# A change to a kernel

A Trainium2 kernel in raw Bass. Each change is traced through the code before it is run; then its result is given, and at the end why.

## The inputs

From the reference program:

~~~python
D_MODEL = 1024
BATCH = 1
SEQ = 256
DEPTH = 2
N_EVEN = (DEPTH + 1) // 2
N_ODD = DEPTH // 2
MLSTM_HEADS = 4
MLSTM_HEAD_DIM = 128
MLSTM_W = MLSTM_HEADS * MLSTM_HEAD_DIM
MLSTM_CHUNK = 128
CONV_K = 4
NSA_HEADS = 8
NSA_GROUPS = 2
NSA_HPG = NSA_HEADS // NSA_GROUPS
NSA_HEAD_DIM = 64
NSA_W = NSA_HEADS * NSA_HEAD_DIM
NSA_KV_W = NSA_GROUPS * NSA_HEAD_DIM
CMP_LEN = 32
CMP_STRIDE = 16
CMP_HIDDEN = 128
SEL_BLOCK = 64
SEL_TOPK = 16
WINDOW = 512
Q_BLOCK = 128
ROPE_THETA = 500000.0
ROPE_DIM = NSA_HEAD_DIM // 4
EVEN_MIX_W = MLSTM_W + NSA_W
MLSTM_SPLITS = (MLSTM_W,) * 5 + (MLSTM_HEADS, MLSTM_HEADS)
NSA_SPLITS = (NSA_W,) + (NSA_KV_W,) * 6 + (3 * NSA_HEADS, NSA_W)
MLSTM_COLS = sum(MLSTM_SPLITS)
NSA_COLS = sum(NSA_SPLITS)
EVEN_IN_COLS = MLSTM_COLS + NSA_COLS
HGRN_HEADS = 8
HGRN_HEAD_DIM = 128
HGRN_W = HGRN_HEADS * HGRN_HEAD_DIM
HGRN_CHUNK = 64
ODD_IN_COLS = 4 * HGRN_W
EPS = 1e-6
NEG = -1e30
DEPTH_2 = 1
N_META = 16
BLOCK = 128
HEAD_DIM = 64
D_FF = 2816
def setup_inputs(seed=0):
    out = dict(first_inputs(seed))
    for name, value in second_inputs(seed + 1).items():
        if name != "x":
            out[name + "_2"] = value
    return out
def setup_inputs(seed=0):
    import zlib
    import numpy as np
    out = dict(_drawn_inputs(seed))
    spreads = {}
    factors = {'mlstm_conv_b': 8.0,
     'mlstm_head_norm': 8.0,
     'nsa_q_norm': 8.0,
     'nsa_k_norm': 8.0,
     'cmp_k_pos': 8.0,
     'cmp_v_pos': 3.322,
     'hgrn_head_norm': 4.989,
     'ffn1_norm_2': 7.26,
     'mix_norm_2': 4.452,
     'rwkv_w_up_2': 4.806,
     'rwkv_k_k_2': 200.0,
     'rwkv_k_a_2': 3.846,
     'rwkv_lnx_w_2': 195.586,
     'rwkv_lnx_b_2': 194.794,
     'ffn2_norm_2': 27.916,
     'final_norm_2': 22.902}
    for name, (base, spread) in spreads.items():
        noise = np.random.default_rng([zlib.crc32(name.encode()), seed]).standard_normal(out[name].shape)
        drawn = base * np.exp(spread * noise) if base else spread * noise
        out[name] = __import__('jax').numpy.asarray(drawn.astype(out[name].dtype))
    for name, factor in factors.items():
        out[name] = (out[name] * factor).astype(out[name].dtype)
    return out
~~~

## The kernel

This version passes the check below. Parts that the changes do not touch are left out, as marked.

~~~python
from contextlib import ExitStack
import numpy as np
import concourse.bass as bass
from concourse import mybir
F32 = mybir.dt.float32
F32R = mybir.dt.float32r
BF16 = mybir.dt.bfloat16
U32 = mybir.dt.uint32
ALU = mybir.AluOpType
ACT = mybir.ActivationFunctionType
AX = mybir.AxisListType
P = 128
# ... lines 13 to 15 left out
TM = 16
# ... lines 17 to 23 left out
SLOTS = 4
LEVELS = (1, 2, 4, 8, 16, 32, 64)
# ... lines 26 to 32 left out
H_UNITS = 32
# ... lines 34 to 39 left out
U_EO = U_E + E_UNITS + C_UNITS
U_H = U_EO + KT
# ... lines 42 to 48 left out
E_OZ = (23,) + tuple(range(28, 35))
# ... lines 50 to 56 left out
H_F, H_Q, H_Z0, H_IV, H_Z1 = 0, 8, 16, 17, 25
H_OWNER = "v" * 32
# ... lines 59 to 65 stand in the diff
P_Z = {12: 0, 15: 1, 18: 2, 21: 3}
P_VT = {13: 0, 16: 1, 19: 2, 22: 3}
# ... lines 68 to 70 left out
G_HO = G_H + H_UNITS
# ... lines 72 to 85 left out
    at, out = 0, {}
# ... lines 87 to 90 left out
VEC, NVEC = _offsets([
# ... lines 92 to 104 left out
def constants():
# ... lines 106 to 151 left out
    lev = [((row // (2 * b) == col // (2 * b)) & (row % (2 * b) < b) & (col % (2 * b) >= b)) for b in LEVELS]
# ... lines 153 to 162 left out
def pack(i):
# ... lines 164 to 179 left out
    at = [0]
# ... lines 181 to 232 left out
    vec = np.zeros((P, NVEC), np.float32)
# ... lines 234 to 275 left out
    return {"stream": stream, "vec": vec, "row": row, "mat": mat, "cst": constants(),
            "x": np.ascontiguousarray(x_in, np.float32)}
ONCE = {
    "TensorE": (
# ... lines 280 to 290 stand in the diff
    return (0, 1, 2) if b < TM else (0, 1)
def level_count(li, g):
# ... lines 293 to 298 left out
def sums_up_to(tag):
    return sum(SUMMED[n] - 1 for n in NORMS[:NORMS.index(tag) + 1])
# ... lines 301 to 313 left out
def program(nc, stream, vec_d, row_d, mat_d, cst_d, x_d, out_d):
    with ExitStack() as ctx:
        def sb(name, shape, dt=F32, at=ctx):
            return at.enter_context(nc.sbuf_tensor(name, shape, dt))
        sems = {}
        def S(name):
            for engine, names in ONCE.items():
                if name in names:
                    name = engine + "_once"
            if name not in sems:
                sems[name] = ctx.enter_context(nc.semaphore(name))
            return sems[name]
        def once(name):
            for names in ONCE.values():
                if name in names:
                    return S(name), names.index(name) + 1
        ring = sb("ring", [P, SLOTS, KT * P])
        whi = sb("whi", [P, SLOTS, KT * P], F32R)
        wlo = sb("wlo", [P, SLOTS, KT * P], F32R)
# ... lines 333 to 338 stand in the diff
        own.close()
        fxH = sb("fxH", [P, KT, TT], F32R)
        fxL = sb("fxL", [P, KT, TT], F32R)
        sq = sb("sq", [P, KT, TT])
        vec = sb("vec", [P, NVEC])
# ... lines 344 to 362 left out
        th = sb("th", [P, 8, T], at=ev)
        flat_sq = sq[:].rearrange("p a b -> p (a b)")[:, 0:8 * T]
        oz = flat_sq.rearrange("p (a b) -> p a b", b=T)
# ... lines 366 to 368 left out
        rs = sb("rs", [P, 6, T], at=ev)
# ... lines 370 to 375 left out
        hm = sb("hm", [P, 4, T], at=ev)
# ... lines 377 to 395 left out
        hg = ExitStack()
# ... lines 397 to 399 left out
        hA = sb("hA", [P, 8, 2, P], at=hg)
        fK = sb("fK", [P, 8, T], at=hg)
        fQ = sb("fQ", [P, 8, T], at=hg)
        fZ = mixT[:, :, TM:TT]
        fC = flat_sq
# ... lines 405 to 411 stand in the diff
        ff = ExitStack()
# ... lines 413 to 474 left out
            def step(ins, sem=own):
                key = next((e for e, names in ONCE.items() if sem in names), sem)
                n[key] = n.get(key, 0) + 1
                assert key == sem or once(sem)[1] == n[key], sem
                ins.then_inc(S(sem), 1)
                eng.wait_ge(S(sem), n[key])
# ... lines 481 to 483 left out
        def _(sp):
            for k in range(0, KT, 2):
                sp.dma_start(xT[:, k:k + 2, :], x_d[:, k:k + 2, :]).then_inc(S(f"x_in{k // 2}"), 16)
            sp.dma_start(vec[:], vec_d).then_inc(S("early_in"), 16)
            sp.dma_start(cst[:, 0:2 * P], cst_d[:, 0:2 * P]).then_inc(S("early_in"), 16)
            for s in range(SLOTS):
                sp.dma_start(ring[:, s, :], stream[s]).then_inc(S(f"w_ready{s}"), 16)
            sp.dma_start(row[:], row_d.broadcast_to([P, NROW])).then_inc(S("consts_in"), 16)
# ... lines 492 to 495 left out
            with sp.Fori(1, rounds) as it:
                for s in range(SLOTS):
                    sp.wait_ge(S("w_split"), it * SLOTS + (s + 1 - SLOTS))
                    sp.dma_start(ring[:, s, :], stream[it * SLOTS + s]).then_inc(S(f"w_ready{s}"), 16)
            for u in range(rounds * SLOTS, N_UNITS):
                sp.wait_ge(S("w_split"), u - SLOTS + 1)
                sp.dma_start(ring[:, u % SLOTS, :], stream[u]).then_inc(S(f"w_ready{u % SLOTS}"), 16)
# ... lines 503 to 507 left out
        def _(pool):
            def low(s, u):
                pool.wait_ge(S("w_high"), u + 1)
                nc.gpsimd.tensor_tensor(wlo[:, s, :], ring[:, s, :], whi[:, s, :].bitcast(F32),
                                        ALU.subtract).then_inc(S("w_split"), 1)
            def lows(u0, u1):
                r0, r1 = -(-u0 // SLOTS), u1 // SLOTS
                for u in range(u0, r0 * SLOTS):
                    low(u % SLOTS, u)
                if r1 > r0:
                    with pool.Fori(r0, r1) as it:
                        for s in range(SLOTS):
                            low(s, it * SLOTS + s)
                for u in range(r1 * SLOTS, u1):
                    low(u % SLOTS, u)
            def decays(lev):
                b = (LEVELS + (P,))[lev - 1]
                n = 8 * T // (2 * b)
                cv = fC.rearrange("p (n w) -> p n w", w=2 * b)
# ... lines 527 to 538 stand in the diff
                pool.wait_ge(S("sb_out"), 4)
                for i in range(2):
                    nc.gpsimd.tensor_copy(rGI[:, i], one).then_inc(S("r_fill"), 1)
                for li in range(5):
# ... lines 543 to 546 left out
                        pool.wait_ge(S("r_x"), level_count(li - 2, len(groups_at(RW_LEVELS[li - 2])) - 1))
                    m = C("rlev", 6 * 64)[:, (li + 1) * 64:(li + 2) * 64]
# ... lines 549 to 560 stand in the diff
            pool.wait_ge(S("r_u"), 3)
            lows(U_PO, N_UNITS)
        @block.tensor
        def _(pe):
# ... lines 565 to 570 left out
            def weights(u):
                pe.wait_ge(S("w_split"), u + 1)
                return [w[:, u % SLOTS, :].rearrange("p (k n) -> p k n", n=P) for w in (whi, wlo)]
# ... lines 574 to 595 left out
            def token_pair(u, g, ready):
                pe.wait_ge(S("w_split"), u + 2)
# ... lines 598 to 610 left out
            def norm(tag, n):
                i = NORMS.index(tag)
# ... lines 613 to 622 left out
                if tag in ("norm1", "mix"):
                    filler(3)
            def even_in():
                ready = ("norm_h", 0)
                between = {4: (small_columns,), 6: (forget_sums,), 8: (gate_rows, doubled), 10: (queries_ss, compress),
                           11: (queries_rot,), 12: (hidden_rows,), 13: (second_layer,), 14: (kc_ss,), 16: (kc_rot,),
                           18: (compressed_scores,)}
                feature_pair(U_E, G_E, TM, ready)
                for j in range(2, E_UNITS):
                    if j in E_PAIRS:
                        token_pair(even_unit(j), G_E + j, ready)
# ... lines 634 to 659 left out
            def queries_ss():
                pe.wait_ge(*once("nqk_sq"))
# ... lines 662 to 666 left out
            def queries_rot():
# ... lines 668 to 693 left out
            def hidden_rows():
                pe.wait_ge(*once("gelu_ready"))
# ... lines 696 to 699 left out
            def second_layer():
                pe.wait_ge(*once("hx_f"))
# ... lines 702 to 706 left out
            def kc_ss():
                pe.wait_ge(*once("kc_sq"))
                mm(ps[:, 6, 256:256 + NCMP], C("blk"), kct[:, 1, :]).then_inc(S("kc_ss"), 1)
            def kc_rot():
                pe.wait_ge(*once("kc_n"))
                mm(ps[:, 6, 288:288 + NCMP], C("rot"), kct[:, 2, :]).then_inc(S("kc_rot"), 1)
            def forget_sums():
                pe.wait_ge(*once("logf"))
# ... lines 715 to 724 left out
            def mlstm_front(h):
                if h == 0:
                    pe.wait_ge(S("row_max"), 3)
                    pe.wait_ge(S("qk_ready"), 2)
# ... lines 729 to 739 left out
            def mlstm_back(h):
# ... lines 741 to 744 left out
                else:
                    pe.wait_ge(S("mlstm_h"), h)
# ... lines 747 to 752 left out
            def head_squares():
                pe.wait_ge(*once("mh_sq"))
                for h in range(4):
                    m = mm(ps[:, 4 + h, 0:T], C("ones"), rs[:, h, :])
                m.then_inc(S("mh_ss"), 1)
            def compressed_scores():
                pe.wait_ge(*once("kc_ready"))
# ... lines 760 to 766 left out
            def compressed_rows(qt):
                pe.wait_ge(*once("cmp_p"))
# ... lines 769 to 825 left out
            def project_halves():
                for h, half in enumerate(EO_HALVES):
                    for m in range(4):
                        wh, wl = weights(U_EO + 4 * h + m)
                        b = bank(G_EO + m) if h == 0 else (G_EO + m) % MM_BANKS
                        for i in range(2):
                            for n, k in enumerate(half):
                                pe.wait_ge(S("mix_split"), 4 * h + n + 1)
                                last = mm3(ps[:, b, i * T:(i + 1) * T], wh[:, 4 * i + n, :], wl[:, 4 * i + n, :],
                                           fxH[:, k, TM:TT], fxL[:, k, TM:TT], h == 0 and i == 0 and n == 0, h == 1 and n == 3)
                        last.then_inc(S("w_used"), 1)
                        if h == 0 and m == 0:
                            head_squares()
            def hgrn_in():
                ready = ("norm_h", KT)
                feature_pair(U_H, G_H, TM, ready)
                for j in range(2, H_UNITS):
                    if j in H_PAIRS:
                        token_pair(U_H + j, G_H + j, ready)
                    elif j - 1 not in H_PAIRS:
                        feature_tile(U_H + j, G_H + j, TM, ready)
                    if j in LEVEL_AT:
                        level(LEVEL_AT[j])
            def level(lev):
                q = qkl[:, lev % 2, :].rearrange("p (h t w) -> p h t w", h=8, t=2)
                pe.wait_ge(S("lev_qk"), 2 * lev + 2)
                if lev < 8:
                    for j in range(16):
# ... lines 854 to 856 left out
                        if lev and j % 4 == 0:
                            pe.wait_ge(S("lev_a"), 4 * (lev - 1) + j // 4 + 1)
# ... lines 859 to 868 left out
            def hgrn():
# ... lines 870 to 880 left out
                for j in range(4):
                    if j % 2 == 0:
                        pe.wait_ge(*once(("hg_sq", "hg_sq2")[j // 2]))
# ... lines 884 to 887 left out
            def ffn(tag, u0, g0, first, c0):
                d0 = drained("v", g0 - 1)
                xh, xl = acts(tag)
                def gate_up(it, f4):
                    for j in range(2 * f4, 2 * f4 + 2):
                        pe.wait_ge(S("w_split"), it * 8 + (u0 + j + 1))
# ... lines 894 to 1215 left out
        def _(act):
            step, act_n = in_order(act, "act_step")
            def func(out, in_, f, sem="act_step", **kw):
                step(nc.scalar.activation(out, in_, f, **kw), sem)
            LOG_EXP = "natural_log_exp_and_others"
            EXP_TANH = "exp_and_others"
            def square(tag, k, c0, n):
                if tag in LATE:
                    act.wait_ge(S("resid_x"), LATE.index(tag) * KT + k + 1)
# ... lines 1225 to 1231 left out
            def norm(tag, n):
                act.wait_ge(S("norm_ss"), NORMS.index(tag) + 1)
# ... lines 1234 to 1237 left out
                if tag in ("norm0", "norm1", "mix"):
                    for k in range(KT):
                        act.wait_ge(S("norm_x"), ("norm0", "norm1", "mix").index(tag) * KT + k + 1)
# ... lines 1241 to 1275 left out
            def high(v, it=0):
                act.wait_ge(S(f"w_ready{v % SLOTS}"), it * (8 // SLOTS * 16) + 16 * (v // SLOTS + 1))
                nc.scalar.activation(whi[:, v % SLOTS, :], ring[:, v % SLOTS, :], ACT.Copy).then_inc(S("w_high"), 1)
# ... lines 1279 to 1284 left out
            def drain(g, out, width=T, bias=None, rows=P):
                act.wait_ge(S("w_used"), used_by(g))
                kw = {"bias": bias} if bias is not None else {}
                func(out, ps[0:rows, g % MM_BANKS, 0:width], ACT.Identity, "drained_a", **kw)
            def even_in():
# ... lines 1290 to 1292 left out
                for m, j in enumerate(E_OZ):
                    dst[j] = oz[:, m, :]
                for j in range(4):
                    dst[E_NZ + j] = nz[:, j, :]
                between = {3: (masks,), 5: (forget_log,), 8: (queries_sq,), 10: (queries_rs, hidden), 12: (by_feature,),
                           13: (second_layer,), 14: (gates, kc_rs)}
                for j in range(E_UNITS):
                    if E_QK <= j < E_QK + 8:
                        convolved(j)
                    elif E_OWNER[j] == "a":
                        drain(G_E + j, dst[j], bias=V("ev_b", j))
# ... lines 1304 to 1306 left out
                    if j == 18:
                        act.wait_ge(*once("cmp_sub"))
                        func(pc[:], pc[:], ACT.Exp, "cmp_e")
# ... lines 1310 to 1313 left out
                    if j in ATT_AT:
                        attend(ATT_AT[j])
                    if j == 25:
                        act.wait_ge(S("drained_v"), drained("v", G_E + E_QK + 7))
                        func(th[:], qk[:], ACT.Tanh, "qk_th", scale=0.5)
                        nc.scalar.preload_act_table_set(LOG_EXP)
                    if j in ML_AT:
                        mlstm(ML_AT[j])
                    if j == 31:
                        act.wait_ge(S("att_o"), 8)
                        for n in range(4):
                            func(fxH[:, 4 + n, TM:TT], mixT[:, 4 + n, TM:TT], ACT.Copy, "mix_hi")
            def memory_out():
                act.wait_ge(S("qk_ready"), 2)
                func(th[:], oz[:], ACT.Tanh, "oz_th", scale=0.5)
                nc.scalar.preload_act_table_set(LOG_EXP)
                ahead(U_EO)
                act.wait_ge(*once("mh_ss"))
                r = ps[:, 4:8, 0:T]
                func(r, r, ACT.Ln, scale=1.0 / P, bias=eps[:, 0:1])
                func(r, r, ACT.Exp, "mh_rs", scale=-0.5)
# ... lines 1335 to 1338 left out
            def convolved(j):
# ... lines 1340 to 1342 left out
                func(now, now, ACT.Identity, bias=V("ev_b", j))
# ... lines 1344 to 1357 left out
            def hidden():
# ... lines 1359 to 1361 left out
                act.wait_ge(*once("hx_arg"))
# ... lines 1363 to 1366 left out
            def second_layer():
# ... lines 1368 to 1370 left out
                func(kct[:, 1, :], kct[:, 0, :], ACT.Square, "kc_sq")
            def kc_rs():
                act.wait_ge(*once("kc_ss"))
                r = ps[:, 6, 256:256 + NCMP]
                func(r, r, ACT.Ln, scale=1.0 / 64, bias=eps[:, 0:1])
                func(r, r, ACT.Exp, "kc_rs", scale=-0.5)
            def forget_log():
                act.wait_ge(S("fgate"), 2)
                func(gl[:, 1, :], gl[:, 0, :], ACT.Abs)
                func(gl[:, 1, :], gl[:, 1, :], ACT.Exp, scale=-1.0)
                func(ps[:, 7, 64:72], gl[:, 1, :], ACT.Ln, "log1p", bias=eps[:, 2:3])
# ... lines 1382 to 1387 stand in the diff
                    act.wait_ge(S("mlstm_o"), m)
                    if m >= 3:
                        act.wait_ge(S("mlstm_h"), m - 2)
                    func(mad[:, (m - 1) % 2, :], ps[:, 7, T:2 * T], ACT.Abs, "mlstm_d")
                if m < 4:
                    act.wait_ge(S("mlstm_s"), m + 1)
                    if m >= 2:
                        act.wait_ge(S("mlstm_st"), m - 1)
                    func(mem[:, m, :], ps[:, 4, 0:T], ACT.Exp, scale=-1.0)
                    func(mE[:, m % 2, 0:T], ps[:, 5, 0:T], ACT.Exp, scale=-1.0, bias=gl[:, 5, m:m + 1])
                    func(mE[:, m % 2, T:T + P], ps[:, 5, T:T + P], ACT.Exp, "mlstm_e", scale=-1.0,
                         bias=gl[:, 5, 4 + m:5 + m])
                else:
                    act.wait_ge(S("mlstm_h"), 4)
                    func(rs[:, 0:4, :], hm[:], ACT.Square, "mh_sq")
            def attend(p):
                if p >= 1:
                    for turn in range(1 if p <= 4 else 2):
                        t = p - 1 if p <= 4 else 4 + 2 * (p - 5) + turn
# ... lines 1407 to 1410 left out
                if p < 8:
                    nk = P * (p // 4 + 1)
                    act.wait_ge(S("att_max"), p + 1)
                    for g in range(2):
                        for kind in range(2):
                            func(prob[:, p % 2, g, kind * T:kind * T + nk], ps[:, 4 + g, kind * T:kind * T + nk], ACT.Exp, "att_exp",
# ... lines 1417 to 1425 stand in the diff
                    act.wait_ge(S("w_used"), used_by(G_H + j))
                    if j < H_Q:
                        func(now, now, ACT.Tanh, "f_th", scale=0.5, bias=V("fp_b", j))
                    elif j < H_Z0:
                        func(now, now, ACT.Identity, bias=V("qp_b", j - H_Q))
                        func(fQ[:, j - H_Q, :], now, ACT.Tanh, "q_th", scale=0.5)
                    elif j == H_Z0 or j >= H_Z1:
                        m = 0 if j == H_Z0 else j - H_Z1 + 1
                        func(now, now, ACT.Identity, bias=V("z_b", m))
                        func(fZ[:, m, :], now, ACT.Tanh, "z_th", scale=0.5)
                    if j == 9:
                        nc.scalar.preload_act_table_set(LOG_EXP)
                        act.wait_ge(S("f_ready"), 8)
                        func(fF[:], fF[:], ACT.Ln, "f_log")
                        nc.scalar.preload_act_table_set(EXP_TANH)
                    if j in POWERS_AT:
                        powers((POWERS_AT[j],))
# ... lines 1443 to 1450 stand in the diff
                nc.scalar.preload_act_table_set(LOG_EXP)
                meta_high()
                for i in range(2):
                    act.wait_ge(*once(("hg_o", "hg_o2")[i]))
                    func(dif[:, 0, i * 1024:(i + 1) * 1024], ps[:, 4 + 2 * i:6 + 2 * i, :].rearrange("p a b -> p (a b)"), ACT.Square,
                         ("hg_sq", "hg_sq2")[i])
                for i in range(2):
                    act.wait_ge(*once(("hg_ss", "hg_ss2")[i]))
                    r = dif[:, 1, i * 1024:(i + 1) * 1024]
                    func(r, ps[:, 2 * i:2 * i + 2, :].rearrange("p a b -> p (a b)"), ACT.Ln, scale=1.0 / P, bias=eps[:, 0:1])
                    func(r, r, ACT.Exp, ("hg_rs", "hg_rs2")[i], scale=-0.5)
# ... lines 1462 to 1610 left out
        def _(dve):
            step, dve_n = in_order(dve, "dve_step")
            def tt(out, a, b, op, sem="dve_step"):
                step(nc.vector.tensor_tensor(out, a, b, op), sem)
            def ts(out, a, s1, s2, op0, op1=None, sem="dve_step"):
                if op1 is None:
                    step(nc.vector.tensor_scalar(out, a, s1, s2, op0), sem)
                else:
                    step(nc.vector.tensor_scalar(out, a, s1, s2, op0, op1), sem)
            def stt(out, a, s, b, op0, op1, sem="dve_step"):
                step(nc.vector.scalar_tensor_tensor(out=out, in0=a, scalar=s, in1=b, op0=op0, op1=op1), sem)
            def add_square(tag, k, n):
                dve.wait_ge(S("norm_sq"), NORMS.index(tag) * KT + k + 1)
                so_far = sq[:, 0, 0:n] if tag == "norm0" else sq_sum(tag, n)
                tt(sq[:, 0, 0:n] if k == SUMMED[tag] - 1 else so_far, so_far, sq[:, k, 0:n], ALU.add, "norm_sum")
            def low(u):
                dve.wait_ge(S("w_high"), u + 1)
                tt(wlo[:, u, :], ring[:, u, :], whi[:, u, :].bitcast(F32), ALU.subtract, "w_split")
            def norm(tag, c0, n, w):
# ... lines 1630 to 1637 left out
                dve.wait_ge(S("norm_rstd"), NORMS.index(tag) + 1)
                split = tag != "final"
                lag = 1 if first else 2
                for j in range(KT + lag):
# ... lines 1642 to 1647 left out
                    if split and j >= lag:
                        k = j - lag
                        dve.wait_ge(S("norm_hi"), i + k + 1)
                        nc.vector.tensor_tensor(aL[:, k, c0:c0 + n], hT[:, k, c0:c0 + n], aH[:, k, c0:c0 + n].bitcast(F32),
                                                ALU.subtract).then_inc(S("norm_h"), 1)
# ... lines 1653 to 1655 left out
            def mix_low(n, k, c0):
                dve.wait_ge(S("mix_hi"), n)
                tt(aL[:, k, c0:TT], mixT[:, k, c0:TT], aH[:, k, c0:TT].bitcast(F32), ALU.subtract, "mix_split")
            def mix_split(k, c0):
                step(nc.vector.tensor_copy(aH[:, k, c0:TT], mixT[:, k, c0:TT]))
                tt(aL[:, k, c0:TT], mixT[:, k, c0:TT], aH[:, k, c0:TT].bitcast(F32), ALU.subtract, "mix_split")
            def setup():
# ... lines 1663 to 1668 stand in the diff
            def drain_pair(g, outs, off):
                dve.wait_ge(S("w_used"), used_by(g + 1))
# ... lines 1671 to 1673 left out
            def convolved(j):
                g, m = G_E + j, j - E_QK
                dve.wait_ge(S("conv_start"), m + 1)
                for tap in range(3):
                    lag = 3 - tap
                    stt(qk[:, m, lag:T], ps[:, g % MM_BANKS, 0:T - lag], V("conv_w", 4 * m + tap), qk[:, m, lag:T], ALU.mult, ALU.add,
# ... lines 1680 to 1686 stand in the diff
                    if j in (E_V, E_V + 2):
                        m = j - E_V
# ... lines 1689 to 1695 left out
                    if j == 27:
                        dve.wait_ge(*once("qk_th"))
                        for m in range(2):
                            stt(qk[:, 4 * m:4 * m + 4, :], th[:, 4 * m:4 * m + 4, :], 1.0, qk[:, 4 * m:4 * m + 4, :], ALU.add, ALU.mult, "qk_ready")
                    if j in ML_AT:
                        mlstm(ML_AT[j])
                    if j == 32:
                        for n in range(4):
                            at = mixT[:, 4 + n, TM:TT]
                            dve.wait_ge(S("mix_hi"), n + 1)
                            tt(fxL[:, 4 + n, TM:TT], at, fxH[:, 4 + n, TM:TT].bitcast(F32), ALU.subtract, "mix_split")
                dve.sem_inc(S("mix_x"), 4)
                dve_n["mix_x"] = 4
                dve.wait_ge(*once("mh_sq"))
                dve.wait_ge(*once("oz_th"))
                stt(hm[:], th[:, 0:4, :], 1.0, hm[:], ALU.add, ALU.mult)
                stt(oz[:, 4:8, :], th[:, 4:8, :], 1.0, oz[:, 4:8, :], ALU.add, ALU.mult)
                tt(hm[:], hm[:], oz[:, 4:8, :], ALU.mult)
                dve.wait_ge(*once("mh_rs"))
                now = lambda h: ps[:, 4 + h, 0:T]
                for h in range(5):
                    if h < 4:
                        stt(now(h), hm[:, h, :], V("mnorm", h), now(h), ALU.mult, ALU.mult, "mix_x")
                    if h >= 1:
                        dve.wait_ge(S("mix_hi"), h + 4)
                        tt(fxL[:, h - 1, TM:TT], now(h - 1), fxH[:, h - 1, TM:TT].bitcast(F32), ALU.subtract, "mix_split")
# ... lines 1722 to 1726 left out
            def forget():
                dve.wait_ge(*once("log1p"))
# ... lines 1729 to 1739 left out
            def normalized():
                for j in range(6):
                    dve.wait_ge(S("nqk_rs"), j // 2 + 1)
                    r = ps[:, (4, 5, 7)[j // 2], (j % 2) * T:(j % 2 + 1) * T]
                    stt(nqk[:, j, :], nqk[:, j, :], V("nqk", j), r, ALU.mult, ALU.mult, "nqk_n")
            def rotated():
# ... lines 1746 to 1750 left out
                for j, b in enumerate((4, 5, 7)):
                    tt(nqk[:, 2 * j:2 * j + 2, :], nqk[:, 2 * j:2 * j + 2, :], two(b), ALU.add, "rope_done")
# ... lines 1753 to 1758 stand in the diff
            def kc_rot():
                tt(kct[:, 3, :], kct[:, 2, :], C("cosc", NCMP), ALU.mult)
                dve.wait_ge(*once("kc_rot"))
                r = ps[:, 6, 288:288 + NCMP]
                tt(r, r, C("sinc", NCMP), ALU.mult)
                tt(kct[:, 3, :], kct[:, 3, :], r, ALU.add, "kc_ready")
            def compress():
                dve.wait_ge(*once("dup_done"))
                for kind in range(2):
                    d = ps[:, 5 + kind, :].rearrange("p (g n j two) -> p two j g n", g=2, n=16, two=2)
                    for a in range(2):
                        at = VEC[("kpos", "vpos")[kind]] + 8 * a
# ... lines 1771 to 1777 left out
            def hidden():
                x = ps[0:2 * NCMP, 6, 0:2 * P]
                dve.wait_ge(*once("hx_sq"))
                tt(hx[:, 1, :], hx[:, 1, :], x, ALU.mult, "hx_arg")
                dve.wait_ge(*once("hx_th"))
# ... lines 1783 to 1795 left out
            def compressed():
# ... lines 1797 to 1803 left out
                dve.wait_ge(*once("gates_th"))
                gates = small[:, :, 8:32]
                ts(gates, gates, 0.5, 0.5, ALU.mult, ALU.add)
                dve.wait_ge(*once("cmp_e"))
# ... lines 1808 to 1833 left out
            def residual(tag, g0, c0, scale=1.0):
                wide = TT if tag in ("ffn1", "mix") else T
                for m in range(KT + 1):
                    if m < KT:
# ... lines 1838 to 1842 left out
                        if tag in LATE:
                            stt(late_tile(m), out, scale, xT[:, m, c0:TT], ALU.mult, ALU.add, "drained_v")
                            step(nc.vector.tensor_copy(xT[:, m, c0:TT], late_tile(m)), "resid_x")
                        else:
                            stt(xT[:, m, c0:TT], out, scale, xT[:, m, c0:TT], ALU.mult, ALU.add, "drained_v")
# ... lines 1848 to 1851 left out
                if tag in LATE:
                    dve.wait_ge(S("norm_rstd"), NORMS.index(tag) + 1)
            def low_half(tag, k):
                high, low = [t[:, k, TM:TT] for t in acts(tag)]
                dve.wait_ge(S("norm_hi"), NORMS.index(tag) * KT + k + 1)
                stt(low, late_tile(k), V(tag, k), high.bitcast(F32), ALU.mult, ALU.subtract, "norm_h")
            def meta_low():
                for k in range(KT):
                    high, low = [t[:, k, 0:TM] for t in acts("ffn1")]
# ... lines 1861 to 1887 stand in the diff
                    if j in H_PAIRS:
                        m = j - H_IV
                        drain_pair(G_H + j, [ivt[:, :, (m + i) * P:(m + i + 1) * P] for i in range(2)], ROW["iv"] + m * P)
                    elif j - 1 not in H_PAIRS:
                        m = 0 if j == H_Z0 else j - H_Z1 + 1
                        twice_gated(G_H + j, fZ[:, m, :], "z_th", m)
# ... lines 1894 to 1899 stand in the diff
            def banks_of(lev):
                for j in range(4):
                    dve.wait_ge(S("lev_s"), 4 * lev + j + 1)
                    out = hA[:, 2 * j:2 * j + 2].rearrange("p h t w -> p (h t w)")
                    src = ps[:, 4 + j, :]
                    if lev == 0:
                        v = lambda ap: ap.rearrange("p (n w) -> p n w", n=4)
                        tt(v(out), v(src), mid(C("ident"), 4), ALU.mult, "lev_a")
                    else:
                        b = LEVELS[lev - 1]
                        v = lambda ap, n: ap.rearrange("p (n m w) -> p n m w", n=n, w=2 * b)[:, :, :, b:]
                        m = v(C("hlev", 7 * P)[:, (lev - 1) * P:lev * P], 1).broadcast_to([P, 4, P // (2 * b), b])
                        step(nc.vector.copy_predicated(v(out, 4), m.bitcast(U32), v(src, 4)), "lev_a")
            def products(lev):
# ... lines 1914 to 1917 left out
                dve.wait_ge(S("lev_e"), 2 * lev)
                if lev >= 3:
                    dve.wait_ge(S("lev_s"), 4 * (lev - 1))
                tt(o[:, :, 0:b], d[:, :, 0:b], flat(fK)[:, :, 0:b], ALU.mult, "lev_qk")
                tt(o[:, :, b:], d[:, :, b:], flat(fQ)[:, :, b:], ALU.mult, "lev_qk")
            def hgrn():
# ... lines 1924 to 1927 left out
                for h in range(KT + 1):
                    at = slice(h * T, (h + 1) * T)
                    if h in (0, 4):
                        dve.wait_ge(*once(("hg_rs", "hg_rs2")[h // 4]))
# ... lines 1932 to 1937 left out
            def ffn(u0, g0, first, c0):
                d0 = drained("v", g0 - 1)
                def pair(it, f4, f):
# ... lines 1941 to 1955 left out
                    nc.vector.tensor_tensor(fL[:, f, c0:TT], prod, fH[:, f, c0:TT].bitcast(F32),
                                            ALU.subtract).then_inc(S("drained_v"), 1)
# ... lines 1958 to 1966 left out
            def mixer_in():
                k = pr[:, 4:8, 1:1 + TT]
                flat = lambda t: t[:].rearrange("p a b -> p (a b)")
                def raw_keys():
                    for j in range(4):
                        ts(pK[:, j, :], k[:, j, :], V("k_k", j), None, ALU.mult, sem="kk_raw" if j == 3 else "dve_step")
# ... lines 1973 to 1978 left out
                def key_lengths():
                    dve.wait_ge(*once("kk_ss"))
                    ts(pT[:], ps[:, 4:8, 0:TT], 1e-24, None, ALU.max, sem="kk_n2")
# ... lines 1982 to 2146 left out
~~~

## The check

Each version is built for the chip and then run in the instruction-level simulator with its race detector on. The run must end, and the outputs must be finite and agree with the reference within bounds. A version can fail by a data race, a semaphore race, a deadlock, NaN or inf, wrong values, a read of memory that it has not written, or a refusal by the build. The simulator fills memory that was never written with NaN and refuses most reads of bytes that still belong to an earlier tile.

## Change 1, to the kernel above

~~~diff
--- before.py
+++ after.py
@@ -59,7 +59,9 @@
 H_PAIRS = (17, 19, 21, 23)
 LEVEL_AT = {18: 0, 20: 1, 22: 2, 24: 3, 26: 4, 27: 5, 29: 6, 30: 7, 31: 8}
 POWERS_AT = {16: 0, 18: 1, 20: 2, 22: 3, 24: 4, 26: 5, 27: 6, 28: 7}
-DECAYS_AT = {20: 1, 21: 2, 23: 3, 25: 4, 27: 5, 28: 6, 30: 7, 31: 8}
+DECAYS_AT = {20: 1, 21: 2, 23: 3, 25: 4, 27: 5, 28: 6, 30: 7}
+V_LOW_AT = {10: 13, 14: 17, 18: 21, 20: 23, 22: 25, 24: 27, 26: 29, 27: 31}
+V_LOWS = tuple(V_LOW_AT.values())
 P_RWKV = [12, 13, 4, 5, 6, 7, 0, 1, 2, 3] + [None] * 12 + [8, 9, 10, 11]
 P_STICK = [None] * 10 + [(n, j) for j in range(4) for n in "qkv"] + [None] * 4
 P_OWNER = "".join("a" if t is None else "v" for t in P_RWKV)
@@ -280,11 +282,11 @@
         "small_t", "bcum", "gate_rows", "dup_done", "nqk_ss", "nqk_rot", "hx_t", "w2_done", "kc_ss", "kc_rot",
         "cmp_s", "mh_ss", "hg_o", "hg_o2", "hg_ss", "hg_ss2", "lora_w", "lora_a", "kk_ss", "bonus", "g_out"),
     "ScalarE": (
-        "log1p", "nqk_sq", "hx_sq", "hx_th", "hx_f", "kc_sq", "gates_th", "nz_th", "kc_rs", "cmp_e", "qk_th",
-        "mh_sq", "oz_th", "mh_rs", "lb_th", "f_log", "hg_sq", "hg_sq2", "hg_rs", "hg_rs2",
+        "log1p", "nqk_sq", "hx_sq", "hx_th", "hx_f", "kc_sq", "gates_th", "nz_th", "lb_th", "kc_rs", "cmp_e", "qk_th",
+        "mh_sq", "oz_th", "mh_rs", "f_log", "hg_sq", "hg_sq2", "hg_rs", "hg_rs2",
         "lora_th", "g_th", "decay_th", "a_th", "kk_sq", "kk_rs", "e_c", "e_cx", "e_nc", ),
     "VectorE": (
-        "logf", "hx_arg", "gelu_ready", "kc_n", "kc_ready", "cmp_sub", "cmp_p", "lb_arg", "f_scan",
+        "lb_arg", "logf", "hx_arg", "gelu_ready", "kc_n", "kc_ready", "cmp_sub", "cmp_p", "f_scan",
         "kk_raw", "kk_n2", "cum", "cum_x", "bonus_in", "g_in", "bonus_out"),
 }
 def groups_at(b):
@@ -333,6 +335,7 @@
         aH = sb("aH", [P, KT, TT], F32R)
         aL = sb("aL", [P, KT, TT], F32R)
         xT = sb("xT", [P, KT, TT])
+        lbs = sb("lbs", [P, 6, 8])
         own = ExitStack()
         hT = sb("hT", [P, KT, TT], at=own)
         mixT = sb("mixT", [P, KT, TT], at=own)
@@ -405,7 +408,6 @@
         ivt = sb("ivt", [P, 2, D], at=hg)
         dif = sb("dif", [P, 2, 8 * T], at=hg)
         qkl = sb("qkl", [P, 2, 8 * T], at=hg)
-        lbs = sb("lbs", [P, 6, 8], at=hg)
         hX = sb("hX", [P, 8, P], at=hg)
         hg.close()
         b1.close()
@@ -527,12 +529,7 @@
                 d = dif[:, (lev - 1) % 2, :].rearrange("p (n w) -> p n w", w=2 * b)
                 if lev >= 3:
                     pool.wait_ge(S("lev_qk"), 2 * lev - 2)
-                if lev < 8:
-                    nc.gpsimd.tensor_tensor(d, cv, cv[:, :, b - 1:b].broadcast_to([P, n, 2 * b]), ALU.subtract).then_inc(S("lev_d"), 1)
-                else:
-                    nc.gpsimd.tensor_tensor(d[:, :, 0:b], cv[:, :, 0:b], cv[:, :, b - 1:b].broadcast_to([P, n, b]),
-                                            ALU.subtract).then_inc(S("lev_d"), 1)
-                    nc.gpsimd.tensor_copy(d[:, :, b:], cv[:, :, b:]).then_inc(S("lev_d"), 1)
+                nc.gpsimd.tensor_tensor(d, cv, cv[:, :, b - 1:b].broadcast_to([P, n, 2 * b]), ALU.subtract).then_inc(S("lev_d"), 1)
             def inverse_starts():
                 one = C("istack", 64).unsqueeze(1).broadcast_to([P, 17, 64])
                 pool.wait_ge(S("bk_ready"), 2)
@@ -549,12 +546,17 @@
                     nc.gpsimd.tensor_tensor(rN[:, li % 2], rN0[:], m.unsqueeze(1).broadcast_to([P, 17, 64]),
                                             ALU.mult).then_inc(S("r_n"), 1)
             pool.wait_ge(S("w_split"), 2)
-            lows(2, U_H + 20)
-            pool.wait_ge(*once("f_scan"))
-            for j in range(20, H_UNITS):
+            lows(2, U_H + V_LOWS[0])
+            for j in range(V_LOWS[0], H_UNITS):
+                if j == 20:
+                    pool.wait_ge(*once("f_scan"))
                 if j in DECAYS_AT:
                     decays(DECAYS_AT[j])
-                low((U_H + j) % SLOTS, U_H + j)
+                if j in V_LOWS:
+                    pool.wait_ge(S("w_split_v"), V_LOWS.index(j) + 1)
+                    pool.sem_inc(S("w_split"), 1)
+                else:
+                    low((U_H + j) % SLOTS, U_H + j)
             lows(U_HO, U_HO + SLOTS)
             lows(U_HO + SLOTS, U_PO)
             inverse_starts()
@@ -1382,6 +1384,8 @@
             def gates():
                 func(small[:, :, 8:32], small[:, :, 8:32], ACT.Tanh, "gates_th", scale=0.5)
                 func(th[:, 0:4, :], nz[:], ACT.Tanh, "nz_th", scale=0.5)
+                act.wait_ge(*once("lb_arg"))
+                func(lbs[:, 0, :], lbs[:, 0, :], ACT.Tanh, "lb_th", scale=0.5)
                 nc.scalar.preload_act_table_set(LOG_EXP)
             def mlstm(m):
                 if m >= 1:
@@ -1417,9 +1421,7 @@
                                  bias=pst[:, p % 2, 0, 2 * g + kind:2 * g + kind + 1],
                                  accum_out=pst[:, p % 2, 1, 2 * g + kind:2 * g + kind + 1])
             def hgrn_in():
-                act.wait_ge(*once("lb_arg"))
                 nc.scalar.preload_act_table_set(EXP_TANH)
-                func(lbs[:, 0, :], lbs[:, 0, :], ACT.Tanh, "lb_th", scale=0.5)
                 for j in range(H_UNITS):
                     now = ps[:, (G_H + j) % MM_BANKS, 0:T]
                     ahead(U_H + j)
@@ -1443,8 +1445,15 @@
             def powers(levels):
                 for lev in levels:
                     b = (LEVELS + (P,))[lev]
-                    act.wait_ge(S("lev_d"), lev + (1 if lev < 7 else 2))
                     d = dif[:, lev % 2, :].rearrange("p (n w) -> p n w", w=2 * b)
+                    if lev == 7:
+                        cv = fC.rearrange("p (n w) -> p n w", w=2 * b)
+                        act.wait_ge(S("lev_qk"), 2 * lev)
+                        for n in range(8):
+                            func(d[:, n, 0:b], cv[:, n, 0:b], ACT.Exp, "lev_e" if n == 7 else "act_step", scale=-1.0, bias=cv[:, n, b - 1:b])
+                        func(d[:, :, b:], cv[:, :, b:], ACT.Exp, "lev_e")
+                        continue
+                    act.wait_ge(S("lev_d"), lev + 1)
                     func(d[:, :, 0:b], d[:, :, 0:b], ACT.Exp, "lev_e", scale=-1.0)
                     func(d[:, :, b:], d[:, :, b:], ACT.Exp, "lev_e")
             def hgrn():
@@ -1663,6 +1672,7 @@
                 for j, v in enumerate((EPS, LNX_EPS, 1.0, 10 * float(np.log(2.0)), -BIG)):
                     step(nc.vector.memset(eps[:, j:j + 1], v), "setup")
             def scaled_vectors():
+                tt(lbs[:, 0, :], vec[:, VEC["lb0"]:VEC["lb0"] + 8], vec[:, VEC["lb1"]:VEC["lb1"] + 8], ALU.subtract, "lb_arg")
                 for name, n, f in (("w0", 8, 0.5), ("mnorm", 4, 0.25), ("hnorm", 8, 0.5), ("nqk", 4, 0.125), ("fp_b", 8, 0.5)):
                     ts(vec[:, VEC[name]:VEC[name] + n], vec[:, VEC[name]:VEC[name] + n], f, None, ALU.mult, sem="setup")
                 ts(vec[:, VEC["nmu"]:VEC["nmu"] + 14], vec[:, VEC["mu"]:VEC["mu"] + 14], -1.0, 1.0, ALU.mult, ALU.add, sem="setup")
@@ -1680,7 +1690,7 @@
                         "drained_v" if tap == 2 else "dve_step")
             def even_in():
                 between = {4: (small_columns,), 5: (forget,), 6: (gate_columns,), 8: (gate_maxima, compress), 10: (normalized, hidden),
-                           11: (rotated,), 15: (kc_n, gated), 16: (kc_rot,), 18: (compressed,)}
+                           11: (rotated,), 15: (kc_n, gated), 16: (kc_rot,), 17: (forget_bounds,), 18: (compressed,)}
                 for j in range(E_UNITS):
                     if j == E_VSW:
                         drain_pair(G_E + E_VSW, [vsw[:, 0], vsw[:, 1]], ROW["vs"])
@@ -1753,6 +1763,13 @@
             def gated():
                 dve.wait_ge(*once("nz_th"))
                 stt(nz[:], th[:, 0:4, :], 1.0, nz[:], ALU.add, ALU.mult)
+            def forget_bounds():
+                lb = lambda j: lbs[:, j, :]
+                dve.wait_ge(*once("lb_th"))
+                ts(lb(1), lb(0), -0.25, 0.25, ALU.mult, ALU.add)
+                ts(lb(2), lb(1), -1.0, 1.0, ALU.mult, ALU.add)
+                ts(lb(3), lb(1), 0.5, None, ALU.mult)
+                ts(lb(4), lb(1), -0.5, None, ALU.mult)
             def kc_n():
                 dve.wait_ge(*once("kc_rs"))
                 stt(kct[:, 2, :], kct[:, 0, :], V("kcn"), ps[:, 6, 256:256 + NCMP], ALU.mult, ALU.mult, "kc_n")
@@ -1861,27 +1878,22 @@
                     dve.wait_ge(S("meta_hi"), k + 1)
                     stt(low, xT[:, k, 0:TM], V("ffn1", k), high.bitcast(F32), ALU.mult, ALU.subtract, "meta_lo")
             def hgrn_in():
-                lb = lambda j: lbs[:, j, :]
-                l0, l1 = vec[:, VEC["lb0"]:VEC["lb0"] + 8], vec[:, VEC["lb1"]:VEC["lb1"] + 8]
-                tt(lb(0), l0, l1, ALU.subtract, "lb_arg")
-                dve.wait_ge(*once("lb_th"))
-                ts(lb(1), lb(0), -0.25, 0.25, ALU.mult, ALU.add)
-                ts(lb(2), lb(1), -1.0, 1.0, ALU.mult, ALU.add)
-                ts(lb(3), lb(1), 0.5, None, ALU.mult)
-                ts(lb(4), lb(1), -0.5, None, ALU.mult)
-                step(nc.vector.memset(dif[:, 0, :], 1.0))
-                step(nc.vector.memset(dif[:, 0, :].rearrange("p (n w) -> p n w", w=P)[:, :, 0:1], 0.0))
                 for j in range(8):
                     now = ps[:, (G_H + j) % MM_BANKS, 0:T]
                     dve.wait_ge(S("f_th"), j + 1)
                     ts(fF[:, j, :], now, lbs[:, 1, j:j + 1], lbs[:, 2, j:j + 1], ALU.mult, ALU.add, "f_ready")
                     ts(fK[:, j, :], now, lbs[:, 4, j:j + 1], lbs[:, 3, j:j + 1], ALU.mult, ALU.add, "drained_v")
                 for m in range(8):
+                    if m == 0:
+                        step(nc.vector.memset(dif[:, 0, :], 1.0))
+                        step(nc.vector.memset(dif[:, 0, :].rearrange("p (n w) -> p n w", w=P)[:, :, 0:1], 0.0))
                     twice_gated(G_H + H_Q + m, fQ[:, m, :], "q_th", m)
                     if m == 3:
                         dve.wait_ge(*once("f_log"))
                         step(nc.vector.tensor_tensor_scan(fC, dif[:, 0, :], fF[:].rearrange("p a b -> p (a b)"),
                                                           0.0, ALU.mult, ALU.add), "f_scan")
+                    if H_Q + m in V_LOW_AT:
+                        low_of_unit(V_LOW_AT[H_Q + m])
                 dve.sem_inc(S("lev_qk"), 2)
                 dve_n["lev_qk"] = 2
                 for j in range(H_Z0, H_UNITS):
@@ -1894,6 +1906,12 @@
                     if j in LEVEL_AT and LEVEL_AT[j] < 8:
                         products(LEVEL_AT[j] + 1)
                         banks_of(LEVEL_AT[j])
+                    if j in V_LOW_AT:
+                        low_of_unit(V_LOW_AT[j])
+            def low_of_unit(j):
+                u = U_H + j
+                dve.wait_ge(S("w_high"), u + 1)
+                tt(wlo[:, u % SLOTS, :], ring[:, u % SLOTS, :], whi[:, u % SLOTS, :].bitcast(F32), ALU.subtract, "w_split_v")
             def twice_gated(g, out, ready, m):
                 dve.wait_ge(S(ready), m + 1)
                 stt(out, out, 1.0, ps[:, g % MM_BANKS, 0:T], ALU.add, ALU.mult, "drained_v")
~~~

### Trace

1. The diff, hunk by hunk.
 - Tables: `DECAYS_AT` loses level 8; `V_LOW_AT` and `V_LOWS` (13, 17, 21, 23, 25, 27, 29, 31) appear.
 - `ONCE`: `lb_th` moves behind `nz_th`, and `lb_arg` moves to the front.
 - `lbs` [P, 6, 8] moves from `hg` to the permanent stack.
 - Pool `decays` loses its level-8 branch. Its main loop starts at 13 and relays `w_split_v` into `w_split`.
 - ACT: `gates` gains the `lbs` Tanh, `hgrn_in` loses it together with its wait, and `powers` gains level 7 straight from `fC`.
 - DVE: `scaled_vectors` gains `lb_arg`, `forget_bounds` runs at 17, the `dif` memsets move to `m == 0`, and `low_of_unit` is new.

2. Once-lists. ACT runs `14: (gates, kc_rs)`, so the order is `gates_th`, `nz_th`, `lb_th`, `kc_rs`, as in the new tuple. On DVE `lb_arg` must precede `logf`, which `forget` gives at 5. The call of `scaled_vectors` is left out. Its other results include `nqk`, used at 10, and `mnorm`; its place beside `setup` fits the front of the list. No printed line contradicts the order assertion.

3. `lbs`. It takes 6*8*4 = 192 bytes per partition, now permanent, and `own`'s overlays shift together. Nothing printed can alias it. Row 0 is written by `lb_arg`, then by ACT after `once("lb_arg")`; rows 1 to 4 are written after `once("lb_th")`; the first read of rows 1, 2, 3 and 4 is in DVE `hgrn_in`, on the same engine after stepped writes. No unwritten byte is read. Does `forget_bounds` at 17 block? ACT issues `lb_th` before `kc_rs`, which DVE already needs at 15, so it adds no new cycle.

4. Removed ACT wait on `lb_arg`. It also held ACT until DVE entered `hgrn_in`. Does `fQ`, in reused space, now get written early? Its first write is at j = 8 after `w_used` for G_H+8, whose bank was drained by DVE in its f loop, so DVE has left the even part. Before j = 8 ACT writes, besides `whi`, only its own PSUM bank, in place, after PE. This closes.

5. `dif` memsets. They now run at m = 0, and the scan that reads `dif[:, 0]` is at m = 3; all are stepped on DVE. Pool's first write of `dif[:, 0]` is `decays(1)`, behind `f_scan`. Closed.

6. Level 7 on ACT. b = 128 and w = 256, so `cv` is 8 rows of 256. The old values were exp(-(cv - cv[127])) for the low half and exp(cv) for the high half. The new ones use `scale=-1.0, bias=cv[:, n, b - 1:b]`, which by the Trainium skill's ScalarE page is func(scale*in + bias): the same numbers. The bias is a [P, 1] operand, which is legal.
 - Buffer: `dif[:, 7 % 2]` is `dif[:, 1]`, last read by `products(6)`. The wait is `lev_qk` >= 14; the count is 2 from `sem_inc` plus 2 for each of products 1 to 6, which is 14. It also places ACT after `f_scan`, since that DVE instruction was stepped earlier.
 - `lev_e` still rises by 2 at this level (n = 7 and the high half), giving 16 for `products(8)`.
 - `lev_d` ends at 7, and ACT's largest printed wait is 6 + 1 = 7.

7. Who splits what. DVE order: m = 2 gives j = 10 and unit 13; m = 6 gives 14 and unit 17; then 18, 20, 22, 24, 26, 27 give 21, 23, 25, 27, 29, 31. Pool waits for index + 1 in the same order, and `w_split_v` reaches 8. Pool's `lows(2, U_H + 13)` joins its loop at 13 without a gap. Each unit adds exactly one to `w_split`.

8. Slot reuse. DVE waits `w_high` >= u+1 as Pool did, so the `wlo` slot has the same guard. SP's reload of the ring waits on `w_split`, which includes the relay and so DVE's read. Ring to DVE to `w_split_v` to Pool to `w_split` to PE is a chain, so PE sees the DVE-written `wlo`.

9. Deadlock by hand. The old code made ACT's `powers(0)` at j = 16 wait on Pool's place behind `low(19)`, so highs run at least three ahead.
 - First: unit 13 needs high(13) by ACT j = 10, before the `q_th` that DVE needs there.
 - Middle: ACT j = 20 waits `lev_d` 3, that is `decays(3)` at Pool 23, past relay 21 (DVE j = 18, needing `lev_e` 2 and PE `level(0)`) and `low(22)`. `decays(3)` needs `lev_qk` 4 from `products(1)`. All precede ACT j = 20.
 - ACT j = 24 waits `decays(5)` at Pool 27, past relay 25 from DVE j = 22, which needs `lev_e` 6 from ACT j = 20.
 - Late: ACT j = 27 waits `decays(7)` at Pool 30, past relay 29 from DVE j = 26, which needs `lev_e` 10 from ACT j = 24 and high(29) by j = 26.
 - Last: unit 31 is four ahead at DVE j = 27. It needs high(31) by ACT j = 28, issued in `ahead` before `powers(7)`, whose `lev_qk` 14 comes from `products(6)`, earlier in DVE j = 27 than this split. No cycle.

10. Relay increments. `pool.sem_inc(S("w_split"), 1)` follows `low(U_H + 12)` with only a wait on `w_split_v` between. Could the relay for 13 count before unit 12's subtract has finished? The PSUM page of the Trainium skill warns that a sequencer-only increment waits for dispatch, not completion. If so, w_split could reach U_H+13, which PE takes as unit 12 ready, with that subtract still running. On timing, DVE's split of 13 needs high(13), one conversion after high(12), and then its own pass plus the wait on `q_th`. Pool's pass starts at high(12) and takes about two DVE passes, so the relay normally arrives later. That is timing, not an ordering line. Relays 17 and 29 have the same shape. Whether `sem_inc` on this queue passes an unfinished engine instruction is not printed, so this remains a real doubt.

11. Weighing. Values, counts, slots and space hold, and no wait cycle appears. The riskiest new access is PE's read of `wlo` for the unit before each relay; only Pool's one queue and the late arrival of `w_split_v` cover it, while every other new access is closed by a semaphore. The forecast leans to a pass, with a semaphore race as the main alternative.

Verdict before the run: it passes the check (chance of passing: 62 in 100).

### Result

The version failed with a semaphore race.

~~~text
SemaphoreRace: Pool (I-155) increments semaphore 110:w_split from 60 to 61 and is not ordered after SP (I-12267)'s wait for it >= 59, which can be met by Pool (I-147) (incremented it to 59) and also by this update: on hardware the wait may pass after either.
~~~

## Trying a fix

Step 10 found it: Pool's `pool.sem_inc(S("w_split"), 1)`, likely I-155's 60 to 61, is not ordered behind I-147's subtract, which counts 59, so SP's wait can pass early. Each relay must first wait for all earlier splits; waiting at the relay covers all eight.

~~~diff
--- before.py
+++ after.py
@@ -555,4 +555,5 @@
                 if j in V_LOWS:
                     pool.wait_ge(S("w_split_v"), V_LOWS.index(j) + 1)
+                    pool.wait_ge(S("w_split"), U_H + j)
                     pool.sem_inc(S("w_split"), 1)
                 else:
~~~

Before relay j, units 0 to U_H+j-1 give `w_split` exactly U_H+j increments, so the new wait is met by Pool's finished subtracts and earlier relays alone. The relay then follows every increment an earlier waiter counts. Pool waits only on work it has already issued, so no cycle, space or new count arises. The remaining risk is a second fault, hidden until now, in the moved forget bounds or the level-7 powers. Chance of passing: 84 in 100.

The patched version passed the check.

The run confirms the cure for the race in the simulator (the patched version was not run on a chip). No hidden second fault showed. The wait serves all eight relays; at each one it holds Pool's queue until the earlier subtracts have finished. "Pool's finished subtracts and earlier relays alone" is false: `lows(2, ...)` starts at unit 2, so the first two counts come from elsewhere, likely DVE's `low(u)`. For the same reason "Pool waits only on work it has already issued" is not exact; Pool has already passed `pool.wait_ge(S("w_split"), 2)` for those two, so the new wait still makes no cycle.

## Why change 1 failed

An increment that a `>=` wait did not count, but that could also meet it, must be ordered after that wait, or after the increments that it counted, as the tools settle it. Before the change, Pool's counts here were all attached to its subtractions, and the handover from the first splits had `pool.wait_ge(S("w_split"), 2)`. By the Trainium skill's PSUM page a chip could be harmed too, though no chip run is shown.

The trace in hindsight. Step 10 found the mechanism, then let it go: "Whether `sem_inc` on this queue passes an unfinished engine instruction is not printed". The PSUM page it had just cited answers that for semaphore operations. The late arrival of `w_split_v` was offered as cover, although it is timing and not order.

The step also took only unit 12 and PE. DVE's `q_th` wait there shows only that the tile of `U_H + 10` is done, so units `U_H + 11` and `U_H + 12` are both open, and SP has a wait for the first of them. All eight relays follow a Pool `low`, not only those for 13, 17 and 29.

Step 8 is incomplete: "SP's reload of the ring waits on `w_split`, which includes the relay" holds for the unit that DVE splits, but the step did not ask about the Pool units before it, whose waits an early relay can meet.

Step 11's "Pool's one queue" does not order a sequencer increment behind unfinished subtracts, and its "every other new access is closed by a semaphore" is false: SP's reload of the slot of `U_H + 11` is not closed. Step 9's "highs run at least three ahead" follows from the old kernel at j = 16 only; elsewhere it rests on `ahead`, which is left out. Step 3's "the first read of rows 1, 2, 3 and 4 is in DVE `hgrn_in`" is false for row 1: `forget_bounds` itself reads `lb(1)`, after the stepped write of it, so no harm follows.

To carry over. Where one engine relays another's completion into a counter that other instructions also raise, check, for each wait on that counter that does not count the relay, that the relay is ordered after that wait or after the increments that it counts. A wait on the counter's full previous value just before the standalone increment is one way to get this; a sequencer increment by itself does not show that earlier engine work has completed.
